# A change to a kernel

A Trainium2 kernel in Tile. Each change is traced through the code before it is run; then its result is given, and at the end why.

## The inputs

From the reference program:

~~~python
D_MODEL = 2048
BATCH = 1
SEQ = 256
DEPTH = 1
HEAD_DIM = 128
DIL_GROUPS = ((128, 1), (512, 4), (2048, 16))
HEADS_PER_DIL_GROUP = 4
N_HEADS_A = HEADS_PER_DIL_GROUP * len(DIL_GROUPS)
N_HEADS_B = 4
WIDTH_A = N_HEADS_A * HEAD_DIM
WIDTH_B = N_HEADS_B * HEAD_DIM
A_OUT = HEADS_PER_DIL_GROUP * HEAD_DIM
D_IN = 3 * WIDTH_A + 3 * WIDTH_B + 2 * D_MODEL
D_FF = 5632
CONV_WIDTH = 3
PLE_DIM = 256
BLOCK = 128
RMS_EPS = 1e-6
ALIBI_MAX = 8.0
kernel_name = 'hybrid_dilated_stickbreak_convffn'
_drawn_inputs = setup_inputs
def setup_inputs(seed: int = 0) -> dict:
    key = jax.random.key(seed)
    ks = jax.random.split(key, 20)
    f32 = jnp.float32
    def nrm(k, shape, scale):
        return jax.random.normal(k, shape, f32) * scale
    def gain(k):
        return 1.0 + 0.05 * jax.random.normal(k, (DEPTH, D_MODEL), f32)
    return {
        'x': nrm(ks[0], (BATCH, SEQ, D_MODEL), 1.0),
        'p': nrm(ks[1], (DEPTH, BATCH, SEQ, PLE_DIM), 1.0),
        'g_mix_pre': gain(ks[2]),
        'w_in': nrm(ks[3], (DEPTH, D_MODEL, D_IN), D_MODEL ** -0.5),
        'w_branch_a': nrm(ks[4], (DEPTH, A_OUT, D_MODEL), A_OUT ** -0.5),
        'w_branch_b': nrm(ks[5], (DEPTH, WIDTH_B, D_MODEL), WIDTH_B ** -0.5),
        'w_out': nrm(ks[6], (DEPTH, D_MODEL, D_MODEL), D_MODEL ** -0.5),
        'g_mix_post': gain(ks[7]),
        'g_ffn_pre': gain(ks[8]),
        'w_up': nrm(ks[9], (DEPTH, D_MODEL, 2 * D_FF), D_MODEL ** -0.5),
        'conv_w': nrm(ks[10], (DEPTH, CONV_WIDTH, 2 * D_FF), CONV_WIDTH ** -0.5),
        'conv_b': nrm(ks[11], (DEPTH, 2 * D_FF), 0.01),
        'w_down': nrm(ks[12], (DEPTH, D_FF, D_MODEL), D_FF ** -0.5),
        'g_ffn_post': gain(ks[13]),
        'w_ple_in': nrm(ks[14], (DEPTH, PLE_DIM, D_MODEL), PLE_DIM ** -0.5),
        'w_ple_gate': nrm(ks[15], (DEPTH, D_MODEL, D_MODEL), D_MODEL ** -0.5),
    }
def setup_inputs(seed=0):
    import zlib
    import numpy as np
    out = dict(_drawn_inputs(seed))
    spreads = {}
    factors = {'conv_b': 7.201}
    for name, (base, spread) in spreads.items():
        noise = np.random.default_rng([zlib.crc32(name.encode()), seed]).standard_normal(out[name].shape)
        drawn = base * np.exp(spread * noise) if base else spread * noise
        out[name] = __import__('jax').numpy.asarray(drawn.astype(out[name].dtype))
    for name, factor in factors.items():
        out[name] = (out[name] * factor).astype(out[name].dtype)
    return out
~~~

## The kernel

This version passes the check below. Parts that the changes do not touch are left out, as marked.

~~~python
import math
from contextlib import ExitStack
import concourse.bass as bass
import concourse.tile as tile
from concourse import mybir
from concourse._compat import with_exitstack
F32 = mybir.dt.float32
F32R = mybir.dt.float32r
AF = mybir.ActivationFunctionType
OP = mybir.AluOpType
PSUM = bass.MemoryType.PSUM
T = 256
D = 2048
KT = D // 128
DH = 128
NS = 4
NFF = 44
NQ = 4
QT = NFF // NQ
WA, WB = 12, 4
EPS = 1e-6
LNEXP = "natural_log_exp_and_others"
NEG = -1.0e30
NRAW = 5
NSPL = 7
FIRST = 4
HEAD = 7
EARLY = 8
WARM = 8
LATE = 2
PAIRS = 4
DROWS = 10
DSUM = {"down": DROWS // 2, "pg": 2}
SETTLE = dict(even=8, turned=9)
TURNED = {("qk", s, 1): 3 for s in (2, 3)}
TURNED |= {("qk", 1, c): n for c, n in ((0, 1), (1, 2), (2, 2), (3, 2), (4, 3))}
STEPS = [(11, 15)] + [(1, 3, 3, 11, 11, 15)] * 3
PACE = {1: (1, 1, 2, 2), 2: (2,), 3: (2,)}
def _plan():
    plan = []
    def add(key, cols, nk, runs=None):
        plan.append((key, cols, runs or [list(range(nk))]))
    def paired(pairs):
        return [(4 * half + c, k) for a, b in pairs for half, k in ((0, a), (1, b), (0, b), (1, a)) for c in range(4)]
    def whole(ks):
        return [(c, k) for k in ks for c in range(8)]
    single = [[k] for k in range(KT)]
    q0 = {"q": (0, 3 * WA), "k": (WA, 3 * WA + WB), "v": (2 * WA, 3 * WA + 2 * WB)}
    def head(kind, s, c):
        return ("w_in", q0[kind][0] + c * NS + s if c < 3 else q0[kind][1] + s)
# ... lines 51 to 99 left out
def _pairs(group):
    key = group[0]
    if key[0] == "gates" or key[:2] == ("pairs", "pg"):
        return PAIRS
    return DROWS // 2 if key[0] == "pairs" else 0
def _plain():
    return [k for k in range(KT) if k % 8 >= PAIRS]
def _order(group):
    _, cols, runs = group
    if isinstance(runs[0], tuple):
        return runs
    return [(c, k) for run in runs for c in range(len(cols)) for k in run]
@with_exitstack
def hybrid_block_kernel(ctx: ExitStack, tc: tile.TileContext, head, gx, pT, convp, bias, masks, gains, w, out):
    nc = tc.nc
    PE, DVE, ACT = nc.tensor, nc.vector, nc.scalar
    keep = ctx.enter_context(tc.tile_pool(name="keep", bufs=1))
    wraw = ctx.enter_context(tc.tile_pool(name="wraw", bufs=NRAW))
    wsp = ctx.enter_context(tc.tile_pool(name="wsp", bufs=NSPL))
    tmp = ctx.enter_context(tc.tile_pool(name="tmp", bufs=1))
    ctx.enter_context(tc.manual_schedule())
    def f(ap):
        return ap.bitcast(F32)
    def scope(name, **kw):
        st = ExitStack()
        return st, st.enter_context(tc.tile_pool(name=name, bufs=1, reuse_waits="tile", **kw))
    NE = EARLY * HEAD // 8
# ... lines 127 to 144 left out
    NI = len(stream)
# ... lines 146 to 159 left out
    raw, hi, lo = {}, {}, {}
    at = {"load": 0, "high": 0, "low": 0, "block": 0, "look": 0, "grow": 0, "hold": False}
    def load(i, a=0, b=1024):
        if i in half_raw:
            b = 512
        if i not in raw:
            raw[i] = wraw.tile([128, 1024], F32, name="raw")
        nc.sync.dma_start(raw[i][:, a:b], w[stream[i] - NE][:, a:b])
# ... lines 168 to 173 left out
    def lend(half, acts):
        for n, i in enumerate(lent[2 * half:2 * half + 2]):
            k = KT // 2 + 4 * n
            hi[i], lo[i] = (acts[:, k + j:k + j + 2].rearrange("p a b -> p (a b)") for j in (0, 2))
    def reach(i):
        room = int(at["look"]) + 1
        while i < NI and (room > 0 or i in lent):
            room -= i not in lent
            i += 1
        return i - 1
    def high(i, a=0, b=1024, src=None):
        if i not in hi:
            hi[i] = wsp.tile([128, 1024], F32R, name="hi")
            lo[i] = wsp.tile([128, 1024], F32R, name="lo")
        if i in sums:
            for n, x in enumerate(weight_sums(i)):
                ACT.activation(hi[i][:, n * 512:(n + 1) * 512], x, AF.Copy)
            return
        if i in part:
            b = 512
        ACT.activation(hi[i][:, a:b], raw[i][:, a:b] if src is None else src, AF.Copy)
    def weight_sums(i):
        a, n = sums[i]
        w0, w1 = raw[a], raw[sums_of[a]]
        if i not in raw:
            if n == 0 or a in by_dma:
                x = mps["mp"].tile([128, 2, 512], F32, name="wsum", tag="wsum")
# ... lines 201 to 212 left out
    def add_ahead(*ms):
        for m in ms:
            if m < len(gate_sums):
                k = (4, 12, 0, 8)[m % PAIRS]
                sum_to(gate_sums[m], gh[:, G + k * T:G + (k + 4) * T])
    def sum_to(i, to):
        nc.sync.dma_start(to, w[stream[i] - NE])
        add_to_sums(i, [to[:, :512], to[:, 512:]])
    def add_to_sums(i, to):
        for x in to:
            nc.gpsimd.dma_start(x, w[stream[i] + 1 - NE][:, 512:], accum_op=OP.add)
        raw[i + 1] = to
    def sum_early(n):
        i = early_sums.pop(0)
        if n != 1:
            sum_to(i, mps["mp"].tile([128, 1024], F32, name="tsum", tag=f"hx{n - 1}" if n else "tsum"))
            return
        to = [tmp.tile([128, 512], F32, name="tsum", tag="t", bufs=2) for _ in range(2)]
        for c, x in enumerate(to):
            nc.sync.dma_start(x, w[stream[i] - NE][:, c * 512:(c + 1) * 512])
        add_to_sums(i, to)
    def low(i, a=0, b=1024, src=None):
        if i in sums:
            for n, x in enumerate(raw[i]):
                to = slice(n * 512, (n + 1) * 512)
                DVE.tensor_tensor(lo[i][:, to], x, f(hi[i][:, to]), OP.subtract)
            if sums[i][1] and sums[i][0] in gate_sums:
                add_ahead(gate_sums.index(sums[i][0]) + PAIRS)
            return
        if i in part:
            b = 512
        DVE.tensor_tensor(lo[i][:, a:b], raw[i][:, a:b] if src is None else src, f(hi[i][:, a:b]), OP.subtract)
    waiting, jobs, mps = [], [], {}
    def defer(*stages):
        waiting.append(list(stages))
    def due():
        if waiting:
            jobs.append(waiting.pop(0))
        now = [j.pop(0) for j in jobs]
        jobs[:] = [j for j in jobs if j]
        return now
    def lows(upto):
        while at["low"] < upto:
            low(at["low"])
            at["low"] += 1
        while at["load"] in place and at["load"] < gone[at["low"]] + NRAW:
            load(place[at["load"]])
            at["load"] += 1
# ... lines 261 to 264 left out
        before = at["high"]
# ... lines 266 to 277 left out
    def flush():
        while waiting or jobs:
            now = due()
            for act, _ in now:
                act and act()
            for _, dve in now:
                dve and dve()
    def block(n=1):
        b = at["block"]
        at["block"] = b + n
        i, c = divmod(b, 8)
        if c == 0:
            tick(i)
        return hi[i][:, c * 128:(c + n) * 128], lo[i][:, c * 128:(c + n) * 128]
    def item():
        h, l = block(8)
        return [(h[:, n:n + 512], l[:, n:n + 512]) for n in (0, 512)]
    plan = iter(_plan())
    def group(key):
        g = next(plan)
        assert g[0] == key, (g[0], key)
        k0, k1 = g[2][0][0], g[2][-1][-1]
        return [(c, k - k0, k == k0, k == k1) for c, k in _order(g)]
    def mul(ps, rhs, first, last, turned=False):
        wh, wl = block()
        if turned:
            PE.matmul(ps[:, :T], wl, rhs[:, :T], start=False, stop=False, skip_group_check=True)
        PE.matmul(ps, wh, rhs, start=first, stop=last, skip_group_check=True)
        if not turned:
            PE.matmul(ps[:, :T], wl, rhs[:, :T], start=False, stop=last, skip_group_check=True)
    held = []
    def mul_first(pss, c, rhs, first=True, late=0):
        ps, (wh, wl) = pss[c], block()
        PE.matmul(ps[:, :T], wh, rhs[:, :T], start=first, stop=False, skip_group_check=True)
        PE.matmul(ps[:, :T], wl, rhs[:, :T], start=False, stop=False, skip_group_check=True)
        held.append((ps, wh, rhs))
        while c == len(pss) - 1 and len(held) > late:
            ps, wh, rhs = held.pop(0)
            PE.matmul(ps[:, T:], wh, rhs[:, T:], start=False, stop=False, skip_group_check=True)
    def mul1(ps, rhs, first, last):
        wh, wl = block()
        PE.matmul(ps, wh, rhs[:, :T], start=first, stop=False, skip_group_check=True)
        PE.matmul(ps, wh, rhs[:, T:], start=False, stop=False, skip_group_check=True)
        PE.matmul(ps, wl, rhs[:, :T], start=False, stop=last, skip_group_check=True)
    def mul3(ps, rhs, first=False):
        wh, wl = block()
        for n, (out, w, x) in enumerate(((ps[:, :T], wh, rhs[:, :T]), (ps[:, :T], wl, rhs[:, :T]),
                                         (ps[:, T:], wh, rhs[:, T:]))):
            PE.matmul(out, w, x, start=first and n == 0, stop=False, skip_group_check=True)
    banks = {"of": [], "n": 0}
    def bank():
        pool, bufs = banks["of"][banks["n"] % len(banks["of"])]
        banks["n"] += 1
        return pool.tile([128, 2 * T], F32, name="mm", bufs=bufs)
    def mm(key, src, fn=mul, ps=None, even=0, turned=None, mid=None):
        ps = bank() if ps is None else ps
        for n, (_, k, first, last) in enumerate(group(key)):
            if mid and n in mid:
                mid[n]()
            if fn is mul1 or n < even:
                mul1(ps[:, :T], src[:, k], first, last and fn is mul1)
            else:
                mul(ps, src[:, k], first, last, n == turned)
        return ps
    def both(ps, then):
        t1 = []
        def act():
            t1.append(tmp.tile([128, T], F32, name="t1", bufs=2))
            ACT.activation(t1[0], ps[:, T:], AF.Copy)
        def sum_to(out):
            DVE.tensor_tensor(out, ps[:, :T], t1[0], OP.add)
            return out
        return act, lambda: then(sum_to)
    def temp(name="s", bufs=2):
        return tmp.tile([128, T], F32, name=name, bufs=bufs)
    eps32 = keep.tile([128, 32], F32, name="epsb")
    epsb = eps32[:, :1]
    gh = keep.tile([128, 4 * KT + KT * T], F32, name="gh", tag="gh")
    g, h = gh[:, :4 * KT], gh[:, 4 * KT:].rearrange("p (k t) -> p k t", k=KT)
    u = keep.tile([128, KT, 2 * T], F32R, name="u", tag="u")
    yT = keep.tile([128, 2 * NS, 2 * T], F32R, name="yT", tag="acc")
    sq = keep.tile([128, 2, T], F32, name="sq")
    pTs = keep.tile([128, 2, 2 * T], F32R, name="pTs")
    ones = keep.tile([128, 128], F32R, name="ones")
    R = keep.tile([128, T], F32, name="R")
    cw = keep.tile([128, 2 * NFF, 4], F32, name="cw")
    Rc = keep.tile([128, 16], F32, name="Rc")
    def stats(t):
        return keep.tile([128, 8], F32, name=f"st{t}")
    for t in range(2):
        stats(t)
    def gain(n, k):
        return g[:, n * KT + k:n * KT + k + 1]
    def usplit(dst, k, src, gn=None, low=True):
        ACT.activation(dst[:, k, :T], src, AF.Copy, scale=1.0 if gn is None else gn)
        if low:
            ulow(dst, k, src, gn)
    def ulow(dst, k, src, gn=None):
        if gn is None:
            DVE.tensor_tensor(dst[:, k, T:], src, f(dst[:, k, :T]), OP.subtract)
        else:
            DVE.scalar_tensor_tensor(dst[:, k, T:], src, gn, f(dst[:, k, :T]), op0=OP.mult, op1=OP.subtract)
    def square(src):
        s2 = temp("t", 2)
        ACT.activation(s2, src, AF.Square)
        return s2
    def squares(src, k):
        if k < 2:
            return lambda: ACT.activation(sq[:, k], src[:, k], AF.Square), None
        s2 = []
        return (lambda: s2.append(square(src[:, k])),
                lambda: DVE.tensor_tensor(sq[:, k % 2], sq[:, k % 2], s2[0], OP.add))
    def squares2(src, ks):
        s2 = []
        def act():
            for k in ks:
                s2.append(sq if k == 0 else tmp.tile([128, 2, T], F32, name="s2", bufs=2))
                ACT.activation(s2[-1], src[:, k:k + 2], AF.Square)
        def dve():
            for k, t in zip(ks, s2):
                if k:
                    DVE.tensor_tensor(sq, sq, t, OP.add)
        return act, dve
    def rstd(ps):
        ln = tmp.tile([128, T], F32, name="ln")
        ACT.activation(ln, ps[:, :T], AF.Ln, scale=1.0 / D, bias=epsb)
        ms = tmp.tile([128, T], F32, name="ms")
        DVE.tensor_scalar(ms, ps[:, :T], 1.0 / D, EPS, op0=OP.mult, op1=OP.add)
        y = tmp.tile([128, T], F32, name="y")
        ACT.activation(y, ln, AF.Exp, scale=-0.5)
        DVE.scalar_tensor_tensor(ln, y, -0.5, y, op0=OP.mult, op1=OP.mult)
        DVE.tensor_tensor(ms, ms, ln, OP.mult)
        DVE.scalar_tensor_tensor(R, ms, 1.5, y, op0=OP.add, op1=OP.mult)
    def halves():
        sp = tmp.tile([128, 2 * T], F32R, name="sp", tag="s2", bufs=2)
        DVE.tensor_tensor(sq[:, 0], sq[:, 0], sq[:, 1], OP.add)
        ACT.activation(sp[:, :T], sq[:, 0], AF.Copy)
        DVE.tensor_tensor(sp[:, T:], sq[:, 0], f(sp[:, :T]), OP.subtract)
        return sp
    def total(ps, sp):
        for n in range(2):
            PE.matmul(ps[:, :T], ones, sp[:, n * T:(n + 1) * T], start=n == 0, stop=n == 1)
        rstd(ps)
    Rq = tmp.tile([128, T], F32, name="Rq", tag="ms")
    H = T // 2
    Q, K, V, biases = {}, {}, {}, {}
    ACT.preload_act_table_set(LNEXP)
    NB = HEAD * 128
    G = 4 * KT
    hd_sc, hd = scope("hd")
    hd = hd.tile([128, G + EARLY * (T + NB)], F32, name="hd")
    first_in = hd[:, G:].rearrange("p (k c) -> p k c", k=EARLY)
    def pieces(k):
        cuts = {k * NB, (k + 1) * NB, *(c for c in range(0, EARLY * NB, 1024) if k * NB < c < (k + 1) * NB)}
        cuts = sorted(cuts | ({k * NB + 384} if k < 2 else set()))
        return [(a // 1024, a % 1024, (b - 1) % 1024 + 1, first_in[:, k, T + a - k * NB:T + b - k * NB])
                for a, b in zip(cuts, cuts[1:])]
    DVE.memset(f(ones), 1.0)
    DVE.memset(eps32, EPS)
    def early(k):
        o = G + k * (T + NB)
        cuts = [o if k else 0, o + T + 384, o + T + NB] if k < 2 else [o, o + T + NB]
        for c, d in zip(cuts, cuts[1:]):
            nc.sync.dma_start(hd[:, c:d], head[:, c:d])
    def inputs(a, b):
        nc.sync.dma_start(gh[:, G + a * T:G + b * T], gx[:, G + a * T:G + b * T])
# ... lines 444 to 453 left out
    pm1 = ctx.enter_context(tc.tile_pool(name="pm1", bufs=1, space=PSUM))
# ... lines 455 to 457 left out
    wide = pat.tile([128, 1024], F32, name="S")
    pss += [wide[:, :512], wide[:, 512:], pat.tile([128, 512], F32, name="po")]
    warm = pat.tile([128, 512], F32, name="z")
    def filler(n):
        for _ in range(n):
            PE.matmul(warm[:, :128], f(ones), f(ones), start=True, stop=True)
# ... lines 464 to 490 left out
    for c, k, first, last in todo:
        if c == 0:
            if k == EARLY:
                at["grow"] = 0.5
                defer(*[squares2(h, (j, j + 2)) for j in range(EARLY, KT, 4)])
            if EARLY - 2 <= k < KT - 2:
                usplit(u, k + 2, h[:, k + 2], hd[:, k + 2:k + 3])
# ... lines 498 to 500 left out
        if (c, k) == (3, KT - 2):
            total(pat.tile([128, 2 * T], F32, name="z"), sp)
# ... lines 503 to 517 left out
    mk = ab.tile([128, 4, 128], F32, name="mk")
    ident, keep01, neg = (mk[:, n] for n in range(3))
    tri = ab.tile([128, 128], F32R, name="tri")
    nc.sync.dma_start(mk, masks)
    nc.sync.dma_start(cw, convp)
    def qk_evac(s, c, ps):
        def then(sum_to):
            st, r = (Q, Rq) if c < 4 else (K, R)
            n = "q" if c < 4 else "k"
            if c % 4 == 0:
                st[s] = (ab.tile([128, 4, T], F32, name=n), ab.tile([128, 2, 640 if c < 4 else 896], F32R, name=n + "s"))
            DVE.tensor_tensor(st[s][0][:, c % 4], sum_to(temp()), r, OP.mult)
        def split(lo):
            x, xs = (Q if c < 4 else K)[s]
            a, b, o = split_at("q" if c < 4 else "k", c % 4)
            x, to = x[:, c % 4, a:b], [xs[:, i, o:o + b - a] for i in range(2)]
            if lo:
                DVE.tensor_tensor(to[1], x, f(to[0]), OP.subtract)
            else:
                ACT.activation(to[0], x, AF.Copy)
        defer(both(ps, then), (lambda: split(False), lambda: split(True)))
    def split_at(x, gi):
        if x == "q":
            return (H, T, gi * H) if gi < 3 else (0, T, 3 * H)
        return (0, T, gi * T) if gi < 3 else (0, H, 3 * T)
# ... lines 543 to 546 left out
    qk_evac(0, HEAD, mm(("qk", 0, HEAD), u, ps=pat.tile([128, 512], F32, name="z")))
    defer((lambda: ACT.activation(tri, mk[:, 3], AF.Copy), None))
    pr = bank()
    for t in range(2):
# ... lines 551 to 554 left out
    def v_units(s):
        biases[s] = ab.tile([128, 1152], F32, name="bi")
# ... lines 557 to 569 left out
        V[s] = ab.tile([128, 2, 512], F32R, name="vs"), ab.tile([128, 512], F32, name="v")
        ACT.activation(V[s][0][:, 0], pv[0], AF.Copy, scale=Rc[:, 0:1])
        ACT.activation(V[s][1], pv[1], AF.Copy, scale=Rc[:, 1:2])
        DVE.scalar_tensor_tensor(V[s][0][:, 1], pv[0], Rc[:, 0:1], f(V[s][0][:, 0]), op0=OP.mult, op1=OP.subtract)
    def three(ps, w, x, first, last):
        for n, (i, j) in enumerate(((0, 0), (0, 1), (1, 0))):
            PE.matmul(ps, w[i], x[j], start=first and n == 0, stop=last and n == 2, skip_group_check=True)
    def attention(s):
        (q, qs), (k, ks) = Q[s], K[s]
        def part(x, gi, a, b):
            p, _, o = split_at(x, gi)
            return [(qs if x == "q" else ks)[:, i, o + a - p:o + b - p] for i in range(2)]
        bi = biases[s]
        P = []
        for t in range(2):
            n = 128 * (t + 1)
            ps = pat.tile([128, 1024], F32, name="S")
# ... lines 587 to 592 left out
            e = ab.tile([128, 3 * n], F32, name=f"e{t}")
# ... lines 594 to 601 left out
        ps = pat.tile([128, 512], F32, name="z")
        three(ps[:, :256], part("k", 3, 0, H), part("q", 3, 0, T), True, True)
        PE.matmul(ps[:, 256:384], k[:, 3, 128:], q[:, 3, 128:], start=False, stop=True, skip_group_check=True)
        z = ab.tile([128, 384], F32, name="z")
        l1 = ab.tile([128, 384], F32, name="l1")
# ... lines 607 to 613 left out
        l2 = ab.tile([128, 2, 384], F32R, name="l2", tag="l2")
        ACT.activation(l2[:, 0], l1, AF.Copy)
        DVE.tensor_tensor(l2[:, 1], l1, f(l2[:, 0]), OP.subtract)
        yield
        z2 = []
        def sums():
            ps = pat.tile([128, 512], F32, name="z")
            for c in range(2):
                PE.matmul(ps[:, :384], tri, l2[:, c], start=c == 0, stop=c == 1, skip_group_check=True)
            for c in range(2):
                PE.matmul(ps[:, 128:256], ones, l2[:, c, 256:], start=False, stop=c == 1, skip_group_check=True)
            DVE.tensor_tensor(z, z, ps[:, :384], OP.subtract)
            for c in (0, 256):
                DVE.tensor_tensor(z[:, c:c + 128], z[:, c:c + 128], neg, OP.add)
            ACT.activation(z, z, AF.Exp)
            z2.append(ab.tile([128, 2, T], F32R, name="z2", tag="l2"))
            ACT.activation(z2[0][:, 0], z[:, :T], AF.Copy)
            DVE.tensor_tensor(z2[0][:, 1], z[:, :T], f(z2[0][:, 0]), OP.subtract)
            yield
        pt = [ab.tile([128, 2, 768], F32R, name="pt0"), ab.tile([128, 384], F32, name="pt1")]
        def turned(*kbs):
            for kb in kbs:
                ps = pat.tile([128, 1024], F32, name="S")
# ... lines 637 to 643 left out
                if kb == 0:
                    DVE.tensor_tensor(pt[0][:, 1], ps[:, :3 * w], f(pt[0][:, 0]), OP.subtract)
                yield
        for stage in (sums(), turned(1, 0)) if s else (turned(0), sums(), turned(1)):
            yield from stage
        v, v1 = V[s]
        for b in range(2):
            ps = pat.tile([128, 512], F32, name="z" if b else "po")
# ... lines 652 to 662 left out
    def att_step():
        while stages:
            try:
                next(stages[0])
                return
            except StopIteration:
                stages.pop(0)
# ... lines 670 to 684 left out
    for k in range(2):
        nc.sync.dma_start(pt[k], pT[:, k])
        defer((None, None), (None, None), (lambda k=k: usplit(pTs, k, pt[k], low=False), lambda k=k: ulow(pTs, k, pt[k])))
    def by_token(key, ps, src, at=()):
        assert next(plan)[0] == key
        nk = src.shape[1]
        for k in range(nk):
            wh, wl = block(4)
            for t in range(2):
                xh, xl = (src[:, k, i * T + t * 128:i * T + (t + 1) * 128] for i in range(2))
                PE.matmul(ps[t], xh, wh, start=k == 0, stop=False)
                PE.matmul(ps[t], xh, wl, start=False, stop=False)
                PE.matmul(ps[t], xl, wh, start=False, stop=k == nk - 1)
            for _ in range(at.count(k)):
                yield
    def gate(kind, ps):
        o = mp.tile([128, 2, 4 * 128], F32, name=kind, bufs=1 + (kind == "gb"))
        defer((lambda: [ACT.activation(o[:, t], ps[t], AF.Sigmoid, scale=Rc[:, t:t + 1]) for t in range(2)], None))
        return o
    def times(o, ps, then=None):
        def dve():
            for t in range(2):
                DVE.tensor_tensor(o[:, t], o[:, t], ps[t], OP.mult)
                then and DVE.tensor_tensor(o[:, t], o[:, t], then[:, t], OP.add)
        defer((None, dve))
    def turn_merged(j, o):
        ps = [bank() for _ in range(2)]
# ... lines 712 to 715 left out
        def part(low):
            for n in range(2):
                x, to = ps[n].rearrange("p (a b) -> p a b", a=2), mg[:, j + 2 * n:j + 2 * n + 2]
                if low:
                    DVE.tensor_tensor(to[:, :, T:], x, f(to[:, :, :T]), OP.subtract)
                else:
                    ACT.activation(to[:, :, :T], x, AF.Copy)
        defer((lambda: part(False), lambda: part(True)))
    idt = tmp.tile([128, 128], F32, name="idt", tag="ga", bufs=3)
    ACT.activation(idt, ident, AF.Copy)
# ... lines 726 to 731 left out
    def combine(p):
        ks, y = (p, p + 8), []
        def act():
            y.append(mp.tile([128, 6, 128], F32, name="comb"))
            for n, k in enumerate(ks):
                ACT.activation(y[0][:, 5 - n], h[:, k, :H], AF.Copy, scale=gain(0, k))
        def dve():
            x = y[0]
            DVE.scalar_tensor_tensor(x[:, S3], h[:, ks[0], H:], gain(0, ks[0]), rho, op0=OP.mult, op1=OP.mult)
            DVE.scalar_tensor_tensor(x[:, A22], h[:, ks[1], H:], gain(0, ks[1]), rho, op0=OP.mult, op1=OP.mult)
            DVE.tensor_tensor(x[:, S1], x[:, S3], x[:, A22], OP.subtract)
            DVE.tensor_tensor(x[:, S2], x[:, S1], x[:, 5], OP.subtract)
            DVE.tensor_tensor(x[:, S3], x[:, 5], x[:, S3], OP.subtract)
            DVE.tensor_tensor(x[:, S4], x[:, S2], x[:, S4], OP.add)
            p == PAIRS - 1 and add_ahead(*range(2, PAIRS))
        def split(low):
            for n in range(5):
                if not low:
                    if not halves_of:
                        tag, bufs = spare.pop(0)
                        x = tmp.tile([128, 2, 1 + (tag in ("s2", "t")), 128], F32R, name="sp", tag=tag, bufs=bufs)
                        halves_of.extend(x[:, :, i] for i in range(x.shape[2]))
                    comb[p].append(halves_of.pop(0))
                    ACT.activation(comb[p][n][:, 0], y[0][:, n], AF.Copy)
                else:
                    DVE.tensor_tensor(comb[p][n][:, 1], y[0][:, n], f(comb[p][n][:, 0]), OP.subtract)
        comb.append([])
        defer((act, dve), (lambda: split(False), lambda: split(True)))
    def three_wide(ps, x, w, first=False, last=False):
        for n, (i, j) in enumerate(((0, 0), (0, 1), (1, 0))):
            PE.matmul(ps, x[i], w[j], start=first and n == 0, stop=last and n == 2, skip_group_check=True)
    def gate_groups(j, merged):
# ... lines 764 to 766 left out
        def tokens(k, t):
            return [u[:, k, i * T + t * H:i * T + (t + 1) * H] for i in range(2)]
        for p in range(PAIRS):
# ... lines 770 to 773 left out
            if last:
                ga = mp.tile([128, 2, 512], F32, name="ga")
# ... lines 776 to 785 left out
        gb = mp.tile([128, 2, 512], F32, name="gb", bufs=2)
        r = [Rc[:, t:t + 1] for t in range(2)]
        def add_to(to, ps, t, x, op=OP.add):
            DVE.scalar_tensor_tensor(to, ps, r[t], x, op0=OP.mult, op1=op)
        def sums_dve():
            add_to(gb[:, 0], P6, 0, ga[:, 0])
            add_to(gb[:, 1], P7, 0, gb[:, 0])
            add_to(ga[:, 1], P4, 0, gb[:, 1])
            for n in range(2):
                add_to(gb[:, n], P5, 0, gb[:, n], OP.subtract)
        defer((None, sums_dve))
        c = {(0, 0): P2, (0, 1): P3, (1, 0): bank(), (1, 1): bank()}
        ks = _plain()
        for k in ks:
# ... lines 800 to 803 left out
            if k == ks[4]:
                turn_merged(*merged)
        def ends():
            for n, o in enumerate((ga, gb)):
                for t in range(2):
                    add_to(o[:, t], c[t, n], t, o[:, t])
        defer((None, ends), (lambda: [ACT.activation(o, o, AF.Sigmoid) for o in (ga, gb)], None))
        return ga, gb
    merged = None
    for j in range(0, KT, 4):
        if j:
            ga, gb = gate_groups(j, merged)
        else:
            for kind in ("ga", "gb"):
# ... lines 818 to 820 left out
                if kind == "ga":
# ... lines 822 to 830 left out
                    mg = mp.tile([128, KT, 2 * T], F32R, name="mg")
                    ga = gate("ga", ps)
                    rho = tmp.tile([128, H], F32, name="rho", tag="y")
# ... lines 834 to 849 left out
    u2 = keep.tile([128, KT, 2 * T], F32R, name="u2", tag="u")
    lend(0, u2)
    ACT.preload_act_table_set(LNEXP)
    mix = keep.tile([128, KT, T], F32, name="mix", tag="acc")
    def several(key, n, src, turned=(), even=0, at=None, mid=None):
        pss = [bank() for _ in range(n)]
        for i, (c, k, first, last) in enumerate(group(key)):
            if i == at:
                mid()
            if i < even:
                mul3(pss[c], src[:, k], first)
            else:
                mul(pss[c], src[:, k], first, last, i in turned)
        return pss
    def out_evac(j, ps):
        defer(both(ps, lambda sum_to: sum_to(mix[:, j])), squares(mix, j), scaled(mix, j, 1))
    def scaled(src, j, gi):
        return lambda: ACT.activation(src[:, j], src[:, j], AF.Copy, scale=gain(gi, j)), None
    def square_sum(last):
        DVE.tensor_tensor(sq[:, 0], sq[:, 0], sq[:, 1], OP.add)
        s2 = square(last)
        DVE.tensor_tensor(sq[:, 0], sq[:, 0], s2, OP.add)
# ... lines 872 to 884 left out
    def e_cols(half, after):
        pse, n = [], 0
        for c in range(2):
            assert next(plan)[0] == ("e", 2 * half + c)
            pse += [bank() for _ in range(2)]
            for k in range(2):
                wh, wl = block(4)
                for t in range(2):
                    three_wide(pse[2 * c + t], cut(pTs, k, t), (wh, wl), k == 0, k == 1)
                    n += 1
                    after(n)
        return pse
    def cut(src, k, t):
        return [src[:, k, i * T + t * H:i * T + (t + 1) * H] for i in range(2)]
    def turn(src, dst):
# ... lines 900 to 906 left out
        def scale(n, a=0, b=2):
            if a == 0:
                ts[n] = tmp.tile([128, 2, T], F32, name="ts", tag="s2", bufs=2)
            k = 2 * n
            by = R if b - a == 1 else R.unsqueeze(1).to_broadcast([128, 2, T])
            to = (ts[n][:, a], src[:, k + a]) if b - a == 1 else (ts[n], src[:, k:k + 2])
            DVE.tensor_tensor(*to, by, OP.mult)
        def add(n, a=0, b=2):
            k = 2 * n
            if b - a == 1:
                DVE.tensor_tensor(h[:, k + a], h[:, k + a], ts[n][:, a], OP.add)
            else:
                DVE.tensor_tensor(h[:, k:k + 2], h[:, k:k + 2], ts[n], OP.add)
            for k in range(k + a, k + b):
                usplit(dst, k, h[:, k], gn[k], low=False)
        def rest(k):
            ulow(dst, k, h[:, k], gn[k])
        def keep_e(n):
            c, t = divmod(n, 2)
            ACT.activation(hx[c][:, t], pse[n], AF.Copy)
        def ahead():
            lows(at["high"])
            high(at["high"])
            at["high"] += 1
        keep_e(0)
        ahead()
        SINGLE = 4
# ... lines 934 to 936 left out
        scale(1)
        rest(0)
        add(1)
        rest(1)
        scale(2)
        for c, k, first, last in group("up"):
            if c == 0:
                if k % 2 == 0:
                    n = k // 2 + 1
                    if n < KT // 2:
                        rest(2 * n)
                        n + 1 < KT // 2 and add(n + 1)
                        rest(2 * n + 1)
                        n + 2 < KT // 2 and scale(n + 2)
                if 1 < k < 5:
# ... lines 952 to 960 left out
    def residual():
        return [fp.tile([128, 2, 512], F32, name="hx", tag=f"hx{n}") for n in range(4)]
    hx = residual()
    idf = fp.tile([128, 128], F32, name="idf")
# ... lines 965 to 967 left out
    dram = ctx.enter_context(tc.tile_pool(name="dram", bufs=1, space=bass.MemoryType.DRAM))
    e0 = dram.tile([128, 2, D // 2], F32, name="e0")
    h1 = dram.tile([128, 2, D], F32, name="h1")
    for n in range(2):
        nc.sync.dma_start(e0[:, :, n * 512:(n + 1) * 512], hx[n])
    ff = keep.tile([128, 2, D], F32, name="ff", tag="acc")
    ft = fp.tile([128, QT, 2 * T], F32R, name="ft", tag="ft")
    cpad = fp.tile([128, 4, T + 2], F32, name="cpad", tag="cpad")
    DVE.memset(cpad[:, :, 0:2], 0.0)
    conv, mixed = {}, {}
    def mixing(ps):
        x = keep.tile([128, PAIRS, 2, 4, H], F32R, name="mixed", tag="gh")
        for p in range(ps):
            mixed[p] = x[:, p] if p < PAIRS else fp.tile([128, 2, 4, H], F32R, name="mixed4", tag="hx0")
    def parts(n, k1, k2):
        y = []
        def sums():
            y.append(tmp.tile([128, 4, H], F32, name="y4", tag="s2", bufs=2))
            DVE.tensor_tensor(y[0][:, 0], k1[:, H:], k2[:, H:], OP.subtract)
            DVE.tensor_tensor(y[0][:, 1], y[0][:, 0], k1[:, :H], OP.subtract)
            DVE.tensor_tensor(y[0][:, 2], k1[:, :H], k1[:, H:], OP.subtract)
            DVE.tensor_tensor(y[0][:, 3], y[0][:, 1], k2[:, :H], OP.add)
        def high():
            ACT.activation(mixed[n][:, 0], y[0], AF.Copy)
        def low():
            DVE.tensor_tensor(mixed[n][:, 1], y[0], f(mixed[n][:, 0]), OP.subtract)
        return sums, high, low
    def up_evac(n, ps):
        c = cpad[:, n % 4]
        y = conv[n] = tmp.tile([128, T], F32, name=f"cv{n % 2}", tag=("ga", "gb")[n % 2], bufs=LATE + 1)
# ... lines 998 to 1000 left out
        def act2():
            if n % 2:
                ACT.activation(a, a, AF.Gelu_apprx_tanh)
            ACT.activation(y, c[:, 2:], AF.Identity, scale=cw[:, n, 2:3], bias=cw[:, n, 3:4])
        def dve2():
            DVE.scalar_tensor_tensor(y, c[:, 1:T + 1], cw[:, n, 1:2], y, op0=OP.mult, op1=OP.add)
            DVE.scalar_tensor_tensor(y, c[:, 0:T], cw[:, n, 0:1], y, op0=OP.mult, op1=OP.add)
            if n % 2:
                DVE.tensor_tensor(a, a, y, OP.mult)
        st = [(act_sum, dve_sum), (act2, dve2)]
        if n % 2:
            paired = t % 2 and t < DROWS
            sums, high, low = parts(t // 2, conv[n - 3], a) if paired else (None, None, None)
            def lower():
                ulow(ft, t, a)
                paired and sums()
            st.append((lambda: usplit(ft, t, a, low=False), lower))
            if paired:
                st.append((high, low))
        defer(*st)
    def home(c0):
        def go():
            pt = [bank() for _ in range(2)]
            for t in range(2):
                for k in range(4):
                    PE.transpose(pt[t][:, k * 128:(k + 1) * 128], h[:, c0 + k, t * H:(t + 1) * H], idf)
            defer((lambda: [ACT.activation(hx[c0 // 4][:, t], pt[t], AF.Copy) for t in range(2)], None))
        return go
    def strassen(key, src, pairs, before, after, p1_to):
        assert next(plan)[0] == key
        bk = {}
        def add(name, x, w, last=False):
            first = name not in bk
            if first:
                bk[name] = bank()
            three_wide(bk[name], x, w, first, last)
        def plains(ks):
            for k in ks:
                w2 = item()
                for t in range(2):
                    for n in range(2):
                        add((t, n), cut(src, k, t), w2[n], k == after[-1])
        plains(before)
        for p, (k1, k2) in enumerate(pairs):
            last = p == len(pairs) - 1
            s = [[mixed[p][:, i, n] for i in range(2)] for n in range(4)]
            w11, w22 = item()
            add(1, cut(src, k1, 0), w11, last)
            if last:
                ACT.activation(p1_to, bk[1], AF.Copy)
            add((0, 1), s[3], w22)
            q, t3 = item()
            add(5, s[0], q, last)
            add(7, s[2], t3, last)
            t2, t4 = item()
            add((1, 0), cut(src, k2, 1), t4)
            add(6, s[1], t2, last)
            w21, _ = item()
            add((0, 0), cut(src, k2, 0), w21)
        yield bk
        plains(after)
        yield bk
    def quarter(c0):
        return {(t, n): ff[:, t, c0 + n * 512:c0 + (n + 1) * 512] for t in range(2) for n in range(2)}
    def join_first(o, bk):
        DVE.tensor_tensor(o[0, 1], bk[6], o[0, 0], OP.add)
    def join(o, bk):
        tt = DVE.tensor_tensor
        tt(o[1, 0], bk[7], o[0, 1], OP.add)
        tt(o[1, 1], bk[5], o[1, 0], OP.subtract)
        tt(o[0, 1], bk[5], o[0, 1], OP.subtract)
    def join_to(o, bk, x):
        tt = DVE.tensor_tensor
        x2 = tmp.tile([128, 512], F32, name="x2", tag="s2", bufs=2)
        tt(x2, bk[6], x, OP.add)
        tt(o[0, 0], o[0, 0], x, OP.add)
        tt(x, bk[7], x2, OP.add)
        tt(x2, bk[5], x2, OP.subtract)
        tt(o[1, 0], o[1, 0], x, OP.add)
        tt(x, bk[5], x, OP.subtract)
        tt(o[0, 1], o[0, 1], x2, OP.add)
        tt(o[1, 1], o[1, 1], x, OP.add)
    def ends(o, bk):
        for at in ((0, 0), (0, 1), (1, 0), (1, 1)):
            DVE.tensor_tensor(o[at], o[at], bk[at], OP.add)
    def pad():
        assert next(plan)[0] == "pad"
        at["block"] += 4
    def four(key, ps, src, late=None, by=2, split=0):
        assert next(plan)[0] == key
        nk = src.shape[1]
        got = []
        for k in range(nk):
            if k == nk - 6 and late:
                late()
            got.append(block(4))
            if k < nk - by:
                for t in range(2):
                    three_wide(ps[t], cut(src, k, t), got[k], k == 0)
        for t in range(2):
            whole = nk - split * t
            for k in range(nk - by, whole):
                three_wide(ps[t], cut(src, k, t), got[k], False, k == nk - 1)
            for a in (0, 256):
                for k in range(whole, nk):
                    three_wide(ps[t][:, a:a + 256], cut(src, k, t), [x[:, a:a + 256] for x in got[k]], False, k == nk - 1)
    keys = [("up", n) for n in range(2 * NFF)]
    def mid():
        total(bank(), sp)
        ACT.preload_act_table(AF.Gelu_apprx_tanh)
        for n, ps in enumerate(pss):
            up_evac(n, ps)
    at["grow"] = 1
    defer(*[squares2(h, (k, k + 2)) for k in range(0, KT, 4)])
    for n in range(FIRST, FIRST + 2):
        pss.append(mm(keys[n], u2, mid={3: home(8 * (n - FIRST)), 11: home(8 * (n - FIRST) + 4)}))
    flush()
    sp = halves()
    for n in range(4):
        nc.sync.dma_start(h1[:, :, n * 512:(n + 1) * 512], hx[n])
    mixing(DROWS // 2)
    sm = tmp.tile([128, 2, 16], F32, name="sm", tag="ln")
    ss, base, neg, ln, ms, y1, rs = sm[:, :, :4], *(sm[:, :, n:n + 1] for n in range(4, 10))
    def square_to(t, n):
        junk = tmp.tile([128, 512], F32, name="junk", tag="s2", bufs=2)
        ACT.activation(junk, ff[:, t, n * 512:(n + 1) * 512], AF.Square, accum_out=ss[:, t, n:n + 1])
    def weigh(t, n):
        o = ff[:, t, n * 512:(n + 1) * 512]
        DVE.tensor_tensor(o, o, g3[:, n * 512:(n + 1) * 512], OP.mult)
    def squared(ns):
        defer((lambda: [square_to(t, n) for n in ns for t in range(2)],
               lambda: 0 in ns and [weigh(t, 0) for t in range(2)]))
    AHEAD = (0, 1, 4, 7, 10)[:DROWS // 2]
    for q in range(NQ):
        for n in range(max(len(pss), q * 2 * QT), (q + 1) * 2 * QT):
            settle = n in (len(pss), q * 2 * QT)
            ps = mm(keys[n], u2, **SETTLE if settle else {}, mid={3: mid} if n == len(pss) else None)
            up_evac(n, ps)
            at_n = n - max(len(pss), q * 2 * QT) - 2
            at_n in AHEAD and sum_early(AHEAD.index(at_n))
        end = q == NQ - 1
        if end:
            u3 = keep.tile([128, KT, 2 * T], F32R, name="u3", tag="u")
            lend(1, u3)
        def plain(c):
            ps = [bank() for _ in range(2)]
            def hold():
                lows(lent[-1] + 1)
                at["hold"] = True
            last = end and c == 3
            four(("down", q, 4 * c), ps, ft, *((hold, 4) if last else ()))
            q == 0 and pad()
            if last:
                return ps
            def evac(low, ps=ps, q=q, c=c):
                for t in range(2):
                    to = ff[:, t, c * 512:(c + 1) * 512]
                    if low == (q > 0):
                        if q == 0:
                            ACT.activation(to, ps[t], AF.Copy)
                        else:
                            DVE.tensor_tensor(to, to, ps[t], OP.add)
            defer((lambda: evac(False), lambda: evac(True)))
        q == 0 and plain(2)
        o = quarter(0)
        x = o[0, 0] if q == 0 else tmp.tile([128, 512], F32, name="x1", tag="s2", bufs=2)
        s = strassen(("pairs", "down", q), ft, [(r, r + 1) for r in range(0, DROWS, 2)], [], range(DROWS, QT), x)
        bk = next(s)
        q == 0 and join_first(o, bk)
        defer((None, (lambda bk=bk, o=o: join(o, bk)) if q == 0 else lambda bk=bk, o=o, x=x: join_to(o, bk, x)))
        if end:
            g3 = keep.tile([128, D], F32, name="g3", tag="gh")
            nc.sync.dma_start(g3, gains)
            ACT.preload_act_table_set(LNEXP)
        next(s)
        defer((None, lambda bk=bk, o=o: ends(o, bk)))
        if end:
            hx = residual()
            for n in range(4):
                nc.sync.dma_start(hx[n], h1[:, :, n * 512:(n + 1) * 512])
            squared(range(2))
        q > 0 and plain(2)
        if end:
            squared([2])
        ps = plain(3)
    flush()
    def small(t):
        DVE.scalar_tensor_tensor(ms[:, t], ss[:, t, 3:4], -0.5 / D, neg[:, t], op0=OP.mult, op1=OP.add)
        DVE.scalar_tensor_tensor(ln[:, t], y1[:, t], y1[:, t], ms[:, t], op0=OP.mult, op1=OP.mult)
        DVE.scalar_tensor_tensor(rs[:, t], ln[:, t], 1.5, y1[:, t], op0=OP.add, op1=OP.mult)
    def apply(a, b, ts=range(2)):
        for t in ts:
            x = hx[a // 512][:, t, a % 512:a % 512 + b - a]
            DVE.scalar_tensor_tensor(x, ff[:, t, a:b], rs[:, t], x, op0=OP.mult, op1=OP.add)
    DVE.tensor_reduce(base, ss[:, :, :3], axis=mybir.AxisListType.X, op=OP.add)
    DVE.tensor_scalar(base, base, 1.0 / D, EPS, op0=OP.mult, op1=OP.add)
    DVE.tensor_scalar(neg, base, -0.5, None, op0=OP.mult)
    for t in range(2):
        to = ff[:, t, 3 * 512:]
        DVE.tensor_tensor(to, to, ps[t], OP.add)
        square_to(t, 3)
        ACT.activation(ln[:, t], ss[:, t, 3:4], AF.Ln, scale=1.0 / D, bias=base[:, t])
        ACT.activation(y1[:, t], ln[:, t], AF.Exp, scale=-0.5)
        t == 0 and small(t)
    apply(0, 256, [0])
    small(1)
    apply(0, 256, [1])
    lows(at["high"])
    ee = fp.tile([128, 2 * D + 3 * 512], F32, name="ee", tag="ft")
    xs = [ee[:, 2 * D + n * 512:2 * D + (n + 1) * 512] for n in range(3)]
    xs.append(fp.tile([128, 512], F32, name="xs", tag="cpad"))
    ee = ee[:, :2 * D].rearrange("p (t c) -> p t c", t=2)
    nc.sync.dma_start(ee[:, :, :D // 2], e0)
    turned = {}
    def turn_back(n):
        turned[n] = bank()
        for k in range(2):
            for t in range(2):
                a = (2 * n + k) % 4 * 128
                PE.transpose(turned[n][:, k * T + t * H:k * T + (t + 1) * H], hx[n // 2][:, t, a:a + 128], idf)
    def high3(n):
        x, to = turned[n].rearrange("p (a b) -> p a b", a=2), u3[:, 2 * n:2 * n + 2]
        ACT.activation(to[:, :, :T], x, AF.Copy)
    def save3(n):
        n < PAIRS and ACT.activation(xs[n], turned[n], AF.Copy)
    def low3(n):
        x, to = turned[n].rearrange("p (a b) -> p a b", a=2), u3[:, 2 * n:2 * n + 2]
        DVE.tensor_tensor(to[:, :, T:], x, f(to[:, :, :T]), OP.subtract)
    def mixture(n):
        return parts(n, xs[n][:, :T], xs[n][:, T:])
    def ahead():
        lows(at["high"])
        high(at["high"])
        at["high"] += 1
    def after(n):
        if n == 6:
            turn_back(0)
    pse = e_cols(1, after)
    def keep_e(n):
        c, t = divmod(n, 2)
        ACT.activation(ee[:, t, D // 2 + c * 512:D // 2 + (c + 1) * 512], pse[n], AF.Copy)
    high3(0)
    low3(0)
    apply(256, 512)
    keep_e(0)
    save3(0)
    ps = [bank() for _ in range(2)]
    assert next(plan)[0] == ("pg", 0)
    later = {4: lambda: [weigh(t, 2) for t in range(2)], 6: lambda: [weigh(t, 3) for t in range(2)]}
# ... lines 1250 to 1277 left out
    def finish(spans):
        for t, a, b in spans:
            o = ff[:, t, a:b]
            DVE.tensor_tensor(o, o, ee[:, t, a:b], OP.mult)
            for c in range(a, b, 512):
                x = min(b - c, 512)
                to = ff[:, t, c:c + x]
                DVE.tensor_tensor(to, to, hx[c // 512][:, t, c % 512:c % 512 + x], OP.add)
            nc.sync.dma_start(out[:, t, a:b], o)
    def sigmoid(ps, c, ts=range(2)):
        for t in ts:
            ACT.activation(ff[:, t, c * 512:(c + 1) * 512], ps[t], AF.Sigmoid)
    defer((lambda ps=ps: sigmoid(ps, 0), None))
    for n in range(2, PAIRS):
        made.append(mixture(n))
        defer((None, made[n][0]), made[n][1:])
    o = quarter(512)
    s = strassen(("pairs", "pg"), u3, [(2 * p, 2 * p + 1) for p in range(PAIRS)], range(8, 14), range(14, KT),
                 o[0, 0])
    bk = next(s)
    join_first(o, bk)
    defer((None, lambda bk=bk, o=o: join(o, bk)))
    next(s)
    defer((None, lambda bk=bk, o=o: ends(o, bk)))
    defer((None, lambda: finish([(t, 0, 512) for t in range(2)])))
    for t in range(2):
        defer((lambda t=t: ACT.activation(ff[:, t, 512:1536], ff[:, t, 512:1536], AF.Sigmoid),
               lambda t=t: finish([(t, 512, 1536)])))
    ps = [bank() for _ in range(2)]
# ... lines 1307 to 1315 left out
_OUT = (128, 2, D)
# ... lines 1317 to 1359 left out
_ORDER = ["head", "gx", "pT", "convp", "bias", "masks", "gains", "w"]
def kernel(**inputs):
# ... lines 1362 to 1366 left out
    args = [nc.dram_tensor(f"in_{n}", arrays[n].shape, F32, kind="ExternalInput").ap() for n in _ORDER]
    o = nc.dram_tensor("out_0", _OUT, F32, kind="ExternalOutput").ap()
# ... lines 1369 to 1374 left out
~~~

## The check

Each version is built for the chip and then run in the instruction-level simulator with its race detector on. The run must end, and the outputs must be finite and agree with the reference within bounds. A version can fail by a data race, a semaphore race, a deadlock, NaN or inf, wrong values, a read of memory that it has not written, or a refusal by the build. The simulator fills memory that was never written with NaN and refuses most reads of bytes that still belong to an earlier tile. Tile gives a tile its slot at its first write; tiles of one tag take their slots in the order in which the code first writes them, while other ready work may be reordered; a deadlock over slots is found when the kernel is built.

## Change 1, to the kernel above

~~~diff
--- before.py
+++ after.py
@@ -1072,14 +1072,17 @@
     def join_to(o, bk, x):
         tt = DVE.tensor_tensor
         x2 = tmp.tile([128, 512], F32, name="x2", tag="s2", bufs=2)
-        tt(x2, bk[6], x, OP.add)
-        tt(o[0, 0], o[0, 0], x, OP.add)
-        tt(x, bk[7], x2, OP.add)
-        tt(x2, bk[5], x2, OP.subtract)
-        tt(o[1, 0], o[1, 0], x, OP.add)
-        tt(x, bk[5], x, OP.subtract)
-        tt(o[0, 1], o[0, 1], x2, OP.add)
-        tt(o[1, 1], o[1, 1], x, OP.add)
+        def banks_free():
+            tt(x2, bk[6], x, OP.add)
+            tt(o[0, 0], o[0, 0], x, OP.add)
+            tt(x, bk[7], x2, OP.add)
+            tt(x2, bk[5], x2, OP.subtract)
+        def rest():
+            tt(o[1, 0], o[1, 0], x, OP.add)
+            tt(x, bk[5], x, OP.subtract)
+            tt(o[0, 1], o[0, 1], x2, OP.add)
+            tt(o[1, 1], o[1, 1], x, OP.add)
+        return (None, banks_free), (None, rest)
     def ends(o, bk):
         for at in ((0, 0), (0, 1), (1, 0), (1, 1)):
             DVE.tensor_tensor(o[at], o[at], bk[at], OP.add)
@@ -1166,14 +1169,19 @@
         x = o[0, 0] if q == 0 else tmp.tile([128, 512], F32, name="x1", tag="s2", bufs=2)
         s = strassen(("pairs", "down", q), ft, [(r, r + 1) for r in range(0, DROWS, 2)], [], range(DROWS, QT), x)
         bk = next(s)
-        q == 0 and join_first(o, bk)
-        defer((None, (lambda bk=bk, o=o: join(o, bk)) if q == 0 else lambda bk=bk, o=o, x=x: join_to(o, bk, x)))
+        if q == 0:
+            join_first(o, bk)
+            defer((None, lambda bk=bk, o=o: join(o, bk)))
         if end:
             g3 = keep.tile([128, D], F32, name="g3", tag="gh")
             nc.sync.dma_start(g3, gains)
             ACT.preload_act_table_set(LNEXP)
         next(s)
-        defer((None, lambda bk=bk, o=o: ends(o, bk)))
+        if q == 0:
+            defer((None, lambda bk=bk, o=o: ends(o, bk)))
+        else:
+            ends(o, bk)
+            defer(*join_to(o, bk, x))
         if end:
             hx = residual()
             for n in range(4):
~~~

### Trace

1. Diff, hunk by hunk.
- `join_to`: the eight DVE operations are split into `banks_free` (four) and `rest` (four), and two stages are returned. `x2 = tmp.tile(..., tag="s2", bufs=2)` is now named at call time. Touched: PSUM banks `bk[5]`, `bk[6]`, `bk[7]`, tile `x` (`x1`, tag `s2`), tile `x2` (tag `s2`), and `ff` through `o`.
- Loop over `q`, first part: `join_first` and `join` keep their place for q = 0. For q > 0 nothing is deferred before the second `next(s)`.
- Loop, second part: q = 0 still defers `ends`. For q > 0 `ends(o, bk)` is issued at once and `defer(*join_to(o, bk, x))` queues a two-stage job.

2. Arithmetic of the split. The old order was x2 = bk6+x, o00 += x, x = bk7+x2, x2 = bk5-x2, o10 += x, x = bk5-x, o01 += x2, o11 += x. The new functions contain the same eight in the same order. `ends` now comes before them and only adds `bk[at]` into the same `o[at]`; sums commute up to rounding. All of it is on DVE with the same operands as before, and each operation has at most one PSUM input. The values are unchanged if nothing else falls in between.

3. Banks. `strassen` with `before=[]` opens banks in the order 1, (0,1), 5, 7, (1,0), 6, (0,0), and then (1,1) in `plains(after)`. That is eight banks. For q > 0, `plain(2)` follows and takes two. Does the late reading of 5, 6 and 7 strand PE? `four` runs 11 values of k with `block(4)`, so 44 blocks, or five to six multiples of eight, each calling `tick`. Both stages of `join_to` are due on the first two ticks if the queue is empty, well before `plain(3)` asks for two more banks. The bank rotation list is in left-out lines, but in opening order `plain(2)` meets bank 1, read by ACT into `p1_to`, and (0,1), read by the immediate `ends`. No bank fault appears there.

4. Trips q = 1 and q = 2, tag `s2`. `x1` is first written by `ACT.activation(p1_to, bk[1], AF.Copy)` at the last pair, and `x2` by `tt(x2, bk[6], x, OP.add)` on tick T. With two slots, `x1` and `x2` fill the tag. The earlier `y4` tiles come from `parts`: the last paired one is for t = 9 (n-index 19), whose four stages start during the next `mm` of two ticks and end by the second one, before the 20 items of the pairs. Their readers are therefore issued earlier. After T, the next job in the queue is the `evac` from `plain(2)`, which takes no `s2` tile. `rest` is issued on T+1 and both slots come free. The following quarter's `y4` arrives many ticks later. These trips hold.

5. Trip q = 3, `end` true. What follows `defer(*join_to(o, bk, x))`? Only `residual()`, four DMAs, and `squared(range(2))`; none calls `block`, so no tick lies between the two `defer` calls. `due` executes `jobs.append(waiting.pop(0))` once, then `now = [j.pop(0) for j in jobs]`. Hence:
- tick T: the `join_to` job starts, and `banks_free` is issued.
- tick T+1: the `squared` job starts. `now` holds both `(None, rest)` and `(square_to..., weigh...)`.
A backlog in `waiting` only moves T, since the two jobs are adjacent. In the old version `ends` was a one-stage job ahead of `squared`, and `join_to` was one stage before it, so nothing writing `ff[:, :, :1024]` shared the squares' tick.

6. Which is issued first inside T+1? `flush` shows the convention: `for act, _ in now: act and act()`, then `for _, dve in now: dve and dve()`. Part of `tick` is left out, so its own loop cannot be quoted. The stages are pairs (act, dve) in which the second consumes the first, and `flush` is meant as the same walk over `due()`. On that reading all ACT parts are issued before any DVE part, so the four `square_to` calls precede `rest`.

7. Consequence for values. `square_to(t, n)` reads `ff[:, t, n*512:(n+1)*512]` for n = 0, 1 and t = 0, 1. That is exactly o[0,0], o[0,1], o[1,0], o[1,1] of `quarter(0)`. Three of these still lack `rest`'s addition. `ss` would be taken from incomplete sums. `weigh(t, 0)` is in the DVE part of the later job, so it comes after `rest` and is fine. Taken alone this would be finite and wrong.

8. Does the program get that far? The squares need slots: `junk = tmp.tile([128, 512], F32, name="junk", tag="s2", bufs=2)`. When the first `junk` is written, `x1` and `x2` hold both `s2` slots. The last reader of `x2` is `tt(o[0, 1], o[0, 1], x2, OP.add)` and of `x1` is `tt(o[1, 1], o[1, 1], x, OP.add)`, both in `rest`, both issued after this `junk` write. So ACT's first square must wait for DVE's `rest`.

9. Can DVE reach those reads? The first operation of `rest` is `tt(o[1, 0], o[1, 0], x, OP.add)`, writing `ff[:, 1, 0:512]`. The traced order has `square_to(1, 0)` reading these bytes earlier, so the write waits for that read. `square_to(1, 0)` is behind `square_to(0, 0)` on ACT. The Trainium skill, under PSUM (Engine vs sequencer instructions), calls the ScalarE and VectorE queues strict FIFO. Cycle: `square_to(0, 0)` waits for a slot freed by `rest`; `rest` waits for `square_to(1, 0)`; that one waits behind `square_to(0, 0)`. `ctx.enter_context(tc.manual_schedule())` suggests the written order is kept on each engine, so nothing would lift `square_to(1, 0)` over `square_to(0, 0)` on ACT, or the last operations of `rest` over its first on DVE.

10. Correction to step 7: the wrong sums are not computed, because the slot wait comes first, and a deadlock over slots is found when the kernel is built.

11. Remaining places. `squared([2])` follows `plain(2)` and comes many ticks later, after `rest`. The `g3` tile reuses tag `gh`, where `mixed` lives; its DMA waits for the matmuls of the pairs, and no moved operation touches `gh`. `hx` replaces `mixed4` on tag `hx0`, whose readers were issued before it. The weight stream is unaffected, since the number of `block` calls is unchanged.

12. Weighing. Banks, arithmetic and q = 1, 2 hold. At q = 3 the two-stage job overlaps the squares' tick, and with two `s2` slots held by `x1` and `x2` the `junk` tile cannot get one. The slot deadlock ranks ahead of the stale squares. The only doubt is the unprinted loop in `tick`: issuing job by job would put `rest` first and close both. The forecast is a deadlock reported at build.

Verdict before the run: it deadlocks (chance of passing: 8 in 100).

### Result

The version deadlocked.

~~~text
DeadlockException: Deadlock detected!
Tile junk_12893 (needed by I-12894, InstActivation from kernel.py::1129) is waiting for a slot of tag 's2' of pool 'tmp' (bufs=2); all of that tag's slots are held by x1_12575, x2_12860.
Tile raw_12929 (needed by I-12930, InstDMACopy from kernel.py::167) is waiting for a slot of tag 'raw' (without tag= or offset=, a tile's tag is its name) of pool 'wraw' (bufs=5); all of that tag's slots are held by raw_12817, raw_12829, raw_12841, raw_12875, raw_12905.
If the tiles on a line above must be live at the same time, raise bufs= for their tag or give some of them another tag.
  line 1377, in kernel: with tile.TileContext(nc) as tc:
~~~

## Trying a fix

Steps 5, 8 and 9 found it: `junk_12893`, line 1129, is the first square's tile at q = 3; `x1_12575` and `x2_12860` hold both `s2` slots until `rest`. `raw_12929` is likely stalled behind it. The repair must start the first squares one tick after `rest`.

~~~diff
--- before.py
+++ after.py
@@ -1132,5 +1132,5 @@
         DVE.tensor_tensor(o, o, g3[:, n * 512:(n + 1) * 512], OP.mult)
     def squared(ns):
-        defer((lambda: [square_to(t, n) for n in ns for t in range(2)],
+        defer(*[(None, None)] * (0 in ns), (lambda: [square_to(t, n) for n in ns for t in range(2)],
                lambda: 0 in ns and [weigh(t, 0) for t in range(2)]))
     AHEAD = (0, 1, 4, 7, 10)[:DROWS // 2]
~~~

The empty stage takes tick T+1, where `rest` ends the use of `x1` and `x2`. The squares come at T+2 with complete sums and two free slots. `plain(2)` has 44 blocks, so at least five ticks, and `squared([2])` is still queued afterwards. Empty stages already occur in the `pTs` job. No tile or space is added. What remains open is a second fault among banks or weights in left-out lines; that risk looks small. Chance of passing: 90 in 100.

The patched version passed the check.

The pass confirms that starting the first squares one tick after `rest` lets the build finish with values within bounds; the patched version was not run on a chip. The cause's "must start the first squares one tick after `rest`" is too narrow: any later tick before `ss` is summed does, as does `rest` in the tick before. The patch cures the fault and keeps the whole split. `squared([2])` follows the one-stage `evac` job and needs no mending.

## Why change 1 failed

The deciding rule comes from the code and the message: a slot cannot pass on while a last reader is ordered behind the tile that waits for it. `due` starts one waiting job per call but advances every running one, so a second stage shares its tick with the next job's first, and the message agrees with ACT parts going first.

Before the change all eight operations of `join_to` stood in one stage, with the `ends` job between it and the squares.

On a chip. The build stops while the instructions are being ordered, so no program exists and nothing reaches a chip.

The trace in hindsight. The forecast was right. Steps 5, 6, 8 and 9 decided it.

Step 4's "start during the next `mm` of two ticks and end by the second one" holds with "the second one" read as the second `mm`: a four-stage job needs four ticks, which are two `mm` calls of 16 blocks each, and n-indices 20 and 21 supply them before the pairs. Step 5 says "nothing writing `ff[:, :, :1024]` shared the squares' tick", but `weigh(t, 0)` is in the squares' own stage and writes columns 0 to 511; it only follows them.

Step 6 rested on the unprinted loop of `tick`; the message settles that the first square was ordered ahead of `rest`. The stale sums of step 7, which never ran, are absent from the patched version, where `rest` precedes the squares by a tick.

To carry over. When one deferred stage is split in two, list which later job now shares a tick with the second half, and check whether that job's ACT part takes a slot, or reads data, that only the second half releases or completes.
